# A change to a kernel

A Trainium2 kernel in Tile. Each change is traced through the code before it is run; then its result is given, and at the end why.

## The inputs

From the reference program:

~~~python
D_MODEL = 1024
BATCH = 1
SEQ = 2048
DEPTH = 1
HEAD_DIM = 64
N_Q_HEADS = 8
N_KV_HEADS = 2
Q_PER_KV = N_Q_HEADS // N_KV_HEADS
ATTN_WIDTH = N_Q_HEADS * HEAD_DIM
KV_WIDTH = N_KV_HEADS * HEAD_DIM
WINDOW = 128
ATTN_BLOCK = 128
ROPE_THETA = 10000.0
SSM_HEADS = 8
SSM_HEAD_DIM = 64
SSM_WIDTH = SSM_HEADS * SSM_HEAD_DIM
SSM_GROUPS = 2
HEADS_PER_GROUP = SSM_HEADS // SSM_GROUPS
D_STATE = 128
CONV_WIDTH = 4
CHUNK = 128
CONV_CH = SSM_WIDTH + 2 * SSM_GROUPS * D_STATE
MIX_WIDTH = ATTN_WIDTH + SSM_WIDTH
IN_PROJ = ATTN_WIDTH + 2 * KV_WIDTH + SSM_WIDTH + CONV_CH + SSM_HEADS
D_FF = -(-8 * D_MODEL // (3 * 256)) * 256
N_MOD = 6
EPS = 1e-6
kernel_name = "hymba_swa_sink_ssd_adaln_layer"
~~~

The reference program's inputs, by name, type and shape:

~~~text
x: float32 [1, 2048, 1024]
c: float32 [1, 1024]
positions: int32 [1, 2048]
w_ada: float32 [1, 1024, 6144]
b_ada: float32 [1, 6144]
norm1_w: float32 [1, 1024]
w_in: float32 [1, 1024, 2312]
conv_w: float32 [1, 4, 1024]
conv_b: float32 [1, 1024]
dt_bias: float32 [1, 8]
a_log: float32 [1, 8]
d_skip: float32 [1, 8]
attn_sinks: float32 [1, 8]
ssm_norm_w: float32 [1, 512]
w_out: float32 [1, 1024, 1024]
norm2_w: float32 [1, 1024]
w_gate_up: float32 [1, 1024, 5632]
w_down: float32 [1, 2816, 1024]
final_norm_w: float32 [1024]
~~~

## The kernel

This version passes the check below. Parts that the changes do not touch are left out, as marked.

~~~python
import math
from contextlib import ExitStack, nullcontext
import numpy as np
import concourse.bass as bass
import concourse.tile as tile
from concourse import mybir
from concourse.masks import make_identity
from concourse._compat import with_exitstack
F32 = mybir.dt.float32
F32R = mybir.dt.float32r
I32 = mybir.dt.int32
AF = mybir.ActivationFunctionType
ALU = mybir.AluOpType
P = 128
S = 2048
D = 1024
KT = D // P
T = 512
NB = S // T
NT = T // P
FF = 2816
NF = FF // P
G = 4
EPS = 1e-6
NEG = -1e30
RAW, SPLIT = 5, 6
TMP, M1, M2, M4 = 8, 3, 8, 4
MIX, RATIO_UP = 1.1, 0.64
HALF = 32
ROPE_THETA = 10000.0
# ... lines 31 to 33 left out
PI_IN = float(np.nextafter(np.float32(math.pi), np.float32(0)))
ROUND = 1.5 * 2.0 ** 23
@with_exitstack
def hymba_layer(ctx, tc, xT, crow, pos, wada, wadk, vecs, rows, wq, wkv, wz, wx, wo, wgu, wd4, wd2, outT):
    nc = tc.nc
    cst = ctx.enter_context(tc.tile_pool(name="cst", bufs=1))
    wt = ctx.enter_context(tc.tile_pool(name="wt", bufs=1))
    fw = ctx.enter_context(tc.tile_pool(name="fw", bufs=1))
    mixing, projecting, widening = ExitStack(), ExitStack(), ExitStack()
    sb = mixing.enter_context(tc.tile_pool(name="mix", bufs=1, side="right"))
    xp = widening.enter_context(tc.tile_pool(name="mxp", bufs=1))
    ip = projecting.enter_context(tc.tile_pool(name="inp", bufs=1, side="right"))
    pp = ctx.enter_context(tc.tile_pool(name="pp", bufs=1, space=bass.MemoryType.PSUM))
    dr = ctx.enter_context(tc.tile_pool(name="dr", bufs=1, space=bass.MemoryType.DRAM))
    def big(tag, bufs, dt=F32, pool=sb):
        return pool.tile([P, T], dt, name=tag, tag=tag, bufs=bufs)
    def pair(tag, bufs, dt=F32R, pool=sb):
        two = pool.tile([P, 2, T], dt, name=tag, tag=tag, bufs=bufs)
        return two[:, 0, :], two[:, 1, :]
    def bank(tag, bufs):
        return pp.tile([P, T], F32, name=tag, tag=tag, bufs=bufs)
    def dense():
        return bank("d", 4)
    def side_bank(i):
        return bank(("am", "at", "sm", "st")[i], 1)
    def tmp():
        return big("t", TMP, pool=fw)
    def sums(pool=fw):
        return big("acc", 1, pool=pool)
    class tiles:
        def __init__(self, pool, n1, n2, n4):
            self.pool, self.n1, self.n2, self.n4 = pool, n1, n2, n4
        def m1(self):
            return small([P, 2 * P], "m1", self.n1, pool=self.pool)
        def m2(self):
            return big("m2", self.n2, pool=self.pool)
        def m4(self):
            return self.pool.tile([P, 2, T], F32R, name="m4", tag="m4", bufs=self.n4)
    common, extra = tiles(sb, M1, M2, M4), tiles(xp, 3, 9, 4)
    def norm_bank():
        return dense()
    def small(shape, name, bufs=2, dt=F32, pool=sb):
        return pool.tile(shape, dt, name=name, tag=name, bufs=bufs)
    def const(shape, name, dt=F32, pool=sb):
        return pool.tile(shape, dt, name=name, tag=name, bufs=1)
# ... lines 79 to 90 left out
    ones = const([P, P], "ones", pool=cst)
# ... lines 92 to 103 left out
    for before in (amask[:, 0:P], amask[:, 2 * P:3 * P]):
# ... lines 105 to 116 left out
    def silu_c(i):
        cs, th = csil[:, i * T:(i + 1) * T], common.m2()
        nc.scalar.activation(th, cs, AF.Tanh, scale=0.5)
        nc.vector.scalar_tensor_tensor(cs, th, 1.0, cs, ALU.add, ALU.mult)
    def silu_columns():
        th = tmp()[:, 0:KT]
        nc.scalar.activation(th, ccol, AF.Tanh, scale=0.5)
        nc.vector.scalar_tensor_tensor(ccol, th, 1.0, ccol, ALU.add, ALU.mult)
    mod = const([P, 48], "mod", pool=cst)
    def ada(i, m):
        w = m().rearrange("p h t -> p (h t)").bitcast(F32)
        nc.sync.dma_start(w, wada[i])
        nc.vector.tensor_tensor_reduce(w, w, csil, 0.5, b_ada[:, i:i + 1], ALU.mult, ALU.add, mod[:, i:i + 1])
    def ada_loads(batch, ws):
        for w, src in zip(ws, wadk[batch]):
            nc.sync.dma_start(w.rearrange("p h t -> p (h t)"), src)
        return ws
    def ada_products(ws, out, ks):
        for k in ks:
            nc.tensor.matmul(out[0:1, :], ccol[:, k:k + 1], ws[k // 2][:, k % 2, :], start=k == 0, stop=k == KT - 1)
    def ada_columns(out, turned, d):
        line = tmp()[0:1, :]
        nc.scalar.copy(line, out[0:1, :])
        for j in range(4):
            nc.tensor.matmul(turned[:, 2 * j:2 * j + 2], line[:, j * P:(j + 1) * P], ones[0:1, 0:2], start=True, stop=True)
        got = turned[:, 0:8].rearrange("p (j k) -> p j k", k=2)[:, :, 0]
        for at, src in ((8 + d, got[:, 0:2]), (d, got[:, 2:4])):
            nc.vector.scalar_tensor_tensor(mod[:, at:at + 2], src, 0.5, b_ada[:, at:at + 2], ALU.mult, ALU.add)
        nc.vector.scalar_tensor_tensor(scl1[:, d:d + 2], mod[:, 8 + d:10 + d], 1.0, n1w[:, d:d + 2], ALU.add, ALU.mult)
    def ada_later(i):
        halves = [slice(0, T), slice(T, D)]
        ws = [big("aw", 2, pool=ip) for _ in halves]
        with tc.issue_after(last_fetched.ins):
            for w, hs in zip(ws, halves):
                nc.sync.dma_start(w, wada[i, :, hs])
        for _ in range(2):
            yield
        m, pt = mod[:, i:i + 1], small([P, 1], "part", 2, pool=ip)
        with tc.issue_after(first_done.ins):
            for w, hs, src, dst in zip(ws, halves, (b_ada[:, i:i + 1], pt), (pt, m)):
                nc.vector.tensor_tensor_reduce(w, w, csil[:, hs], 0.5, src, ALU.mult, ALU.add, dst)
        yield
# ... lines 159 to 165 left out
    def rope_tables(lo, hi):
        n = (hi - lo) * HALF
        def work():
            return common.m2()[:, 0:n]
# ... lines 170 to 174 left out
        for dst, turn in ((sin, 0.0), (cos, 0.25)):
# ... lines 176 to 181 left out
            nc.vector.scalar_tensor_tensor(r, k, -TWO_PI_3, r, ALU.mult, ALU.add)
            rope_tables.last = nc.vector.tensor_scalar(r, r, PI_IN, -PI_IN, ALU.min, ALU.max)
            angles.append((dst, r))
        for dst, r in angles:
            nc.scalar.activation(dst[:, lo:hi, :].rearrange("p t j -> p (t j)"), r, AF.Sin)
    def rsqrt(y, ms, n, eng=nc.vector, tag="rsq", pool=cst):
        scr = small([P, 3, n], tag, 1, pool=pool)
        a, b, xh = (scr[:, i, :] for i in range(3))
        nc.vector.tensor_scalar(a.bitcast(I32), ms.bitcast(I32), 1, None, ALU.logical_shift_right)
        nc.vector.tensor_scalar(y.bitcast(I32), a.bitcast(I32), -1.0, float(0x5F3759DF), ALU.mult, ALU.add)
        if eng is nc.gpsimd:
            eng.tensor_scalar(xh, ms, -0.5, 0.0, ALU.mult, ALU.add)
            for _ in range(3):
                eng.tensor_tensor(a, y, y, ALU.mult)
                eng.tensor_tensor(b, a, xh, ALU.mult)
                eng.tensor_scalar(a, b, 1.0, 1.5, ALU.mult, ALU.add)
                eng.tensor_tensor(y, a, y, ALU.mult)
            return
        for _ in range(3):
            nc.vector.tensor_tensor(a, y, y, ALU.mult)
            nc.vector.scalar_tensor_tensor(b, a, -0.5, ms, ALU.mult, ALU.mult)
            nc.vector.scalar_tensor_tensor(y, b, 1.5, y, ALU.add, ALU.mult)
    def split(x, into):
        hi, lo = into
        nc.scalar.activation(hi, x, AF.Copy)
        split.last = nc.vector.tensor_tensor(lo, x, hi.bitcast(F32), ALU.subtract)
        return hi, lo
    split_d = {}
    def weight(src, n, key, store, eng=nc.gpsimd):
        two = wt.tile([P, 2, 528], F32R, name="w", tag="w", bufs=SPLIT)
        hi, lo = two[:, 0, :n], two[:, 1, :n]
        if key in split_d:
            nc.sync.dma_start(two[:, :, :n].bitcast(F32), split_d[key])
            return hi, lo
        raw = wt.tile([P, 528], F32, name="raw", tag="raw", bufs=RAW)
        nc.sync.dma_start(raw[:, :n], src)
        nc.scalar.activation(hi, raw[:, :n], AF.Copy)
        eng.tensor_tensor(lo, raw[:, :n], hi.bitcast(F32), ALU.subtract)
        if store:
            split_d[key] = dr.tile([P, 2, n], F32, name="w_" + "_".join(str(k) for k in key))
            nc.sync.dma_start(split_d[key], two[:, :, :n].bitcast(F32))
        return hi, lo
    def mm3(out, ahi, alo, bhi, blo, first, last):
        nc.tensor.matmul(out, ahi, bhi, start=first, stop=False)
        nc.tensor.matmul(out, ahi, blo, start=False, stop=False)
        mm3.last = nc.tensor.matmul(out, alo, bhi, start=False, stop=last)
    def square_into(acc, x, first, eng=nc.gpsimd, tmp=tmp):
        if first:
            nc.scalar.activation(acc, x, AF.Square)
        else:
            sq = tmp()[:, 0:x.shape[1]]
            nc.scalar.activation(sq, x, AF.Square)
            eng.tensor_tensor(acc, acc, sq, ALU.add)
    def rstd(acc, eng=nc.vector, st=None):
        st, n = norm_bank() if st is None else st, acc.shape[1] // P
        for t in range(n):
            nc.tensor.matmul(st[:, 2 * t:2 * t + 2], acc[:, t * P:(t + 1) * P], ones[:, 0:2], start=True, stop=True)
        return root_of(st, n, eng)
    def root_of(st, n, eng=nc.vector):
        ms = small([P, NT], "ms", 1, pool=cst)[:, 0:n]
        nc.vector.tensor_scalar(ms, st[:, 0:2 * n].rearrange("p (t k) -> p t k", k=2)[:, :, 0], 1.0 / D, EPS,
                                ALU.mult, ALU.add)
        y = small([P, NT], "rstd", 5, pool=cst)[:, 0:n]
        rsqrt(y, ms, n, eng)
        return y
    def quick_root(st, n, pool):
        scr = small([P, 4, NT], "qr", 2, pool=pool)
        ms, root, y, a = (scr[:, i, 0:n] for i in range(4))
        nc.vector.tensor_scalar(ms, st[:, 0:2 * n].rearrange("p (t k) -> p t k", k=2)[:, :, 0], 1.0 / D, EPS,
                                ALU.mult, ALU.add)
        nc.scalar.activation(root, ms, AF.Sqrt)
        nc.vector.reciprocal(y, root)
        nc.vector.tensor_tensor(a, y, y, ALU.mult)
        nc.vector.scalar_tensor_tensor(a, a, -0.5, ms, ALU.mult, ALU.mult)
        nc.vector.scalar_tensor_tensor(y, a, 1.5, y, ALU.add, ALU.mult)
        return y
    def spread(y, eng=nc.vector, bc=None):
        dg, n = tmp(), y.shape[1]
        for t in range(n):
            spread.last = eng.tensor_scalar(dg[:, t * P:(t + 1) * P], ident, y[:, t:t + 1], 0.0, ALU.mult, ALU.add)
        bc = (norm_bank() if bc is None else bc)[:, 0:n * P]
        nc.tensor.matmul(bc, ones, dg[:, 0:n * P], start=True, stop=True)
        return bc
    def modulated(x, bc, scale, shift, into):
        h = tmp()
        nc.vector.scalar_tensor_tensor(h, x, scale, bc, ALU.mult, ALU.mult)
        hi, lo = into
        nc.scalar.activation(hi, h, AF.Identity, bias=shift)
        modulated.last = nc.vector.scalar_tensor_tensor(lo, h, shift, hi.bitcast(F32), ALU.add, ALU.subtract)
        return hi, lo
    def load_x(b, d):
        x = tmp()
        load_x.last = nc.sync.dma_start(x, xT[b, d])
        return x
    def halved(two):
        return two[:, 0, :], two[:, 1, :]
    taken = [0]
    def operand():
        group = taken[0] // 4 % 3
        taken[0] += 1
        return pair(f"hl{group}", 4, pool=xp if group == 2 else ip)
    def norm1(b, h):
        acc = sums()
        for d in range(KT):
            square_into(acc, load_x(b, d), d == 0)
        yield
        y = rstd(acc)
        yield
        bc = big("bc", 1, pool=xp)
        nc.scalar.copy(bc, spread(y))
        yield
        for d in range(KT):
            h.append(modulated(load_x(b, d), bc, scl1[:, d:d + 1], sh1[:, d:d + 1], operand()))
        yield
    q_d = [dr.tile([P, T], F32, name=f"q{t}") for t in range(S // P)]
    z_d = [dr.tile([P, T], F32, name=f"z{t}") for t in range(S // P)]
    kv_d = [dr.tile([P, 2 * P], F32, name=f"kv{t}") for t in range(S // P)]
    xs_d = [dr.tile([8, P, T], F32, name=f"xs{b}") for b in range(NB)]
    dt_of = {}
    def staged():
        return small([P, 256], "so", 6, pool=ip)
    def rope(dst, src, heads, gt, eng=nc.gpsimd):
        s4 = src.rearrange("p (h two j) -> p h two j", two=2, j=HALF)
        d4 = dst.rearrange("p (h two j) -> p h two j", two=2, j=HALF)
        tm = big("s", 3, pool=fw)[:, :heads * 64]
        t4 = tm.rearrange("p (h two j) -> p h two j", two=2, j=HALF)
        c = cos[:, gt, :].unsqueeze(1).broadcast_to([P, heads, HALF])
        s = sin[:, gt, :].unsqueeze(1).broadcast_to([P, heads, HALF])
        for i in range(2):
            nc.vector.tensor_tensor(d4[:, :, i, :], s4[:, :, i, :], c, ALU.mult)
            nc.vector.tensor_tensor(t4[:, :, i, :], s4[:, :, 1 - i, :], s, ALU.mult)
        for i, op in ((0, ALU.subtract), (1, ALU.add)):
            eng.tensor_tensor(d4[:, :, i, :], d4[:, :, i, :], t4[:, :, i, :], op)
    def tokens(b, h, name, srcs, n, toks, bank_of=lambda i: dense()):
        per = 2 if n == 256 else 1
        banks = [bank_of(i) for i in range(len(toks) // per)]
        plan = [(i, t, banks[i // per][:, i % per * n:i % per * n + n]) for i, t in enumerate(toks)]
        for kp in range(KT // 2):
            whi, wlo = weight(srcs[kp], 2 * n, (name, kp), b == (0 if name[0] == "z" else 1) and toks[-1] == NT - 1)
            for e in range(2):
                k, cs = 2 * kp + e, slice(e * n, (e + 1) * n)
                for i, t, out in plan:
                    ts = slice(t * P, (t + 1) * P)
                    mm3(out, h[k][0][:, ts], h[k][1][:, ts], whi[:, cs], wlo[:, cs],
                        k == 0 and i % per == 0, k == KT - 1 and i % per == per - 1)
            if kp < KT // 2 - 1 and (per == 2 or kp % 2):
                yield
        return [(t, out) for _, t, out in plan]
    def queries(b, h):
        yield from two_parts(b, h, "q", wq, lambda part, t, ps: query(b, part, t, ps))
    def query(b, part, t, ps):
        q = staged()
        rope(q, ps, 4, b * NT + t)
        nc.sync.dma_start(q_d[b * NT + t][:, part * 256:part * 256 + 256], q)
    def two_parts(b, h, name, src, done):
        store, banks = b == (0 if name == "z" else 1), [None, None]
        for kh in range(2):
            for part in range(2):
# ... lines 340 to 342 left out
                for kp in (2 * kh, 2 * kh + 1):
                    whi, wlo = weight(src[part][kp], 512, (f"{name}{part}", kp), store)
                    for e in range(2):
                        k, cs = 2 * kp + e, slice(e * 256, (e + 1) * 256)
                        for t, out in enumerate(outs):
                            ts = slice(t * P, (t + 1) * P)
                            mm3(out, h[k][0][:, ts], h[k][1][:, ts], whi[:, cs], wlo[:, cs],
                                k == 0 and t % 2 == 0, k == KT - 1 and t % 2 == 1)
                    if kp % 2 == 0:
                        yield
# ... lines 353 to 356 left out
    def first_columns(h):
        dt_of[0] = small([P, NT, 8], "dt", 3)
        qb, kb = [dense(), dense(), side_bank(2), side_bank(3)], [dense(), dense()]
        for k in range(KT):
            ws, e, ends = first_ws[k // 2], k % 2, (k == 0, k == KT - 1)
            cs, kvs = slice(e * 256, e * 256 + 256), slice(e * 264, e * 264 + 264)
            for t in range(NT):
                ts = slice(t * P, (t + 1) * P)
                for c in range(2):
                    mm3(qb[t][:, c * 256:c * 256 + 256], h[k][0][:, ts], h[k][1][:, ts], ws[c][0][:, cs], ws[c][1][:, cs],
# ... lines 367 to 377 left out
    def key_value(b, t, ps, eng=nc.gpsimd):
        kv = staged()
        rope(kv[:, 0:P], ps[:, 0:P], 2, b * NT + t, eng)
        nc.scalar.copy(kv[:, P:2 * P], ps[:, P:2 * P])
        nc.vector.tensor_tensor(dt_of[b][:, t, :], ps[:, 2 * P:2 * P + 8], dt_bias, ALU.add)
        nc.sync.dma_start(kv_d[b * NT + t], kv)
    def keys_values(b, h, halves=(0, 1), bank_of=lambda i: dense()):
        if b and 0 in halves:
            dt_of[b] = small([P, NT, 8], "dt", 3)
        for half in halves:
            for t, ps in (yield from tokens(b, h, "kv", wkv, 264, (2 * half, 2 * half + 1), bank_of)):
                key_value(b, t, ps)
            yield
# ... lines 391 to 415 left out
    def gated(b, h):
        def gate(part, t, ps):
            z, th = staged(), big("s", 3, pool=fw)[:, 0:256]
            nc.scalar.activation(th, ps, AF.Tanh, scale=0.5)
            nc.vector.scalar_tensor_tensor(z, th, 1.0, ps, ALU.add, ALU.mult)
            nc.sync.dma_start(z_d[b * NT + t][:, part * 256:part * 256 + 256], z)
        yield from two_parts(b, h, "z", wz, gate)
    spill = [dr.tile([8, P, T], F32, name=f"mix{b}") for b in range(NB)]
    mid = [dr.tile([8, P, T], F32, name=f"mid{b}") for b in range(NB)]
# ... lines 425 to 431 left out
        scr = tmp()
# ... lines 433 to 460 left out
    def bc64(v):
        return v.unsqueeze(2).broadcast_to([P, 8, 64])
    def by_head(x):
        return x.rearrange("p (h d) -> p h d", d=64)
# ... lines 465 to 482 left out
        def load(t):
            q, kv = m.m2(), m.m1()
            nc.sync.dma_start(kv, kv_d[b * NT + t])
            nc.sync.dma_start(q, q_d[b * NT + t])
            return q, kv
        held, nxt = None, load(0)
# ... lines 489 to 521 left out
    def load_values(kv, slot):
        v = kv[:, P:2 * P].rearrange("p (r d) -> p r d", d=64)
        vhi, vlo = (v_ring[:, at:at + 256].rearrange("p (r d) -> p r d", d=P)[:, :, 0:64]
                    for at in (slot * 192, (2 + slot) * 192))
        nc.scalar.copy(vhi, v)
        nc.gpsimd.tensor_tensor(vlo, v, vhi.bitcast(F32), ALU.subtract)
    def scores(m, st, qhi, qlo, slots, mask, pair_of):
        mx = st[:, 0, :]
        ns = len(slots)
        mask = mask.rearrange("p (s k) -> p s k", k=P)
        banks = [bank("am", 1), bank("at", 1)]
        for e in range(2):
            js = slice((2 * pair_of + e) * P, (2 * pair_of + e + 1) * P)
            for n, (q, h) in enumerate(((qhi, 0), (qhi, 1), (qlo, 0))):
                for r in range(2):
                    rs = slice(r * 64, (r + 1) * 64)
                    nc.tensor.matmul(banks[r][:, 2 * e * P:(2 * e + ns) * P], q[rs, js],
                                     k_ring[rs, h, 0:ns, :].rearrange("p s k -> p (s k)"), start=e == 0 and n == 0,
                                     stop=e == 1 and n == 2, skip_group_check=True)
        sms = []
        for e in range(2):
            sm = m.m2().rearrange("p (r s k) -> p r s k", r=2, k=P)
            for r in range(2):
                i = 2 * (2 * pair_of + e) + r
                sc = banks[r][:, 2 * e * P:(2 * e + ns) * P].rearrange("p (s k) -> p s k", k=P)
                nc.vector.tensor_tensor_reduce(sm[:, r, 0:ns, :], sc, mask, 1.0, sinks[:, i:i + 1],
                                               ALU.add, ALU.max, mx[:, i:i + 1])
            sms.append(sm)
        return sms
    def probabilities(st, sms, slots, pair_of):
        heads = range(4 * pair_of, 4 * pair_of + 4)
        mx, nm, den, es = (st[:, i, 4 * pair_of:4 * pair_of + 4] for i in range(4))
        ns = len(slots)
        nc.vector.tensor_scalar(nm, mx, -1.0, None, ALU.mult)
        nc.vector.tensor_tensor(es, sinks[:, 4 * pair_of:4 * pair_of + 4], nm, ALU.add)
        for e, i in enumerate(heads):
            sm = sms[i // 2][:, i % 2, 0:ns, :]
            nc.scalar.activation(sm, sm, AF.Exp, bias=nm[:, e:e + 1], accum_out=den[:, e:e + 1])
        nc.scalar.activation(es, es, AF.Exp)
        nc.vector.tensor_tensor(den, den, es, ALU.add)
        nc.vector.reciprocal(den, den)
        for e, i in enumerate(heads):
            sm = sms[i // 2][:, i % 2, 0:ns, :]
            nc.scalar.activation(sm, sm, AF.Copy, scale=den[:, e:e + 1])
    def transposed(sm, pT, ns, at):
        ps = bank(("am", "at")[at], 1)
        for s in range(ns):
            for r in range(2):
                nc.tensor.transpose(ps[:, (2 * s + r) * P:(2 * s + r + 1) * P], sm[:, r, s, :], ident)
        ps = ps[:, :2 * P * ns].rearrange("p (b k) -> p b k", k=P)
        hi, lo = (pT[i][:, 0:2 * ns, at, :] for i in range(2))
        nc.scalar.activation(hi, ps, AF.Copy)
        nc.vector.tensor_tensor(lo, ps, hi.bitcast(F32), ALU.subtract)
    def values(out, pT, slots, half):
        po = bank("am", 1)[:, 0:2 * P]
        for s, slot in enumerate(slots):
            for r in range(2):
                b = 2 * s + r
                vhi, vlo = (v_ring[:, at:at + P] for at in (slot * 192 + r * 64, (2 + slot) * 192 + r * 64))
                phi, plo = (pT[i][:, b].rearrange("p j q -> p (j q)") for i in range(2))
                mm3(po, vhi, vlo, phi, plo, b == 0, b == 2 * len(slots) - 1)
        nc.scalar.copy(out[:, half * 2 * P:(half + 1) * 2 * P], po)
    def ssds(b, stepping, m):
        def load(t):
            xl = m.m4().bitcast(F32).rearrange("p h t -> p (h t)").rearrange("p (c t) -> p c t", c=8)
            z, ts = m.m2(), slice(t * P, (t + 1) * P)
            nc.sync.dma_start(xl, xs_d[b][:, :, ts].rearrange("c p t -> p c t"))
            nc.sync.dma_start(z, z_d[b * NT + t])
            return [xl[:, c, :] for c in range(8)], z
# ... lines 591 to 595 left out
        def factors(t, g):
            hs, u = slice(4 * g, 4 * g + 4), m.m4()
            uhi, ulo = u[:, 0, :], u[:, 1, :]
            nc.vector.tensor_tensor(uhi.rearrange("p (h l) -> p h l", h=4), ub,
                                    ahi[:, t, hs].bitcast(F32).unsqueeze(2).broadcast_to([P, 4, P]), ALU.mult)
            nc.gpsimd.tensor_tensor(ulo.rearrange("p (h l) -> p h l", h=4), ub,
                                    alo[:, t, hs].unsqueeze(2).broadcast_to([P, 4, P]), ALU.mult)
            return uhi, ulo
        def decays(u, cbt):
            sg = bank("sm", 1)
            nc.tensor.matmul(sg, later_r, u[0], start=True, stop=False)
            nc.tensor.matmul(sg, later_r, u[1], start=False, stop=True)
            dm = m.m2()
            nc.scalar.activation(dm, sg, AF.Exp)
            d3 = dm.rearrange("p (h l) -> p h l", h=4)
            nc.vector.tensor_tensor(d3, d3, cbt.unsqueeze(1).broadcast_to([P, 4, P]), ALU.mult)
            return dm
        def turned(y, o, ts):
            ps = bank("st", 1)
            for c in range(4):
                nc.tensor.transpose(ps[:, c * P:(c + 1) * P], y[:, c * P:(c + 1) * P], ident)
            o3 = o.rearrange("p (c t) -> p c t", c=4)
            for c in range(4):
                nc.scalar.activation(o3[:, c, :], ps[:, c * P:(c + 1) * P], AF.Copy, scale=snw[:, c:c + 1])
            nc.sync.dma_start(dst[4:8, :, ts].rearrange("c p t -> p c t"), o3)
        for t in range(NT):
            ts = slice(t * P, (t + 1) * P)
            x, z = nxt
            ecs, edte, etot = (ex[:, i, t, :] for i in range(3))
            u = factors(t, 0)
            ps = bank("st", 1)
            for c in range(4):
                nc.tensor.transpose(ps[:, c * P:(c + 1) * P], x[c], ident)
            xdt, xsd, xdte = m.m2(), m.m2(), m.m2()
            nc.vector.tensor_tensor(by_head(xdt), by_head(ps), bc64(dt[:, t, :]), ALU.mult)
            nc.vector.tensor_tensor(by_head(xsd), by_head(ps), bc64(d_skip), ALU.mult)
            nc.gpsimd.tensor_tensor(by_head(xdte), by_head(xdt), bc64(edte), ALU.mult)
            ps = bank("sm", 1)
            for g in range(2):
                nc.tensor.matmul(ps[:, g * P:(g + 1) * P], x[4 + g], x[6 + g], start=True, stop=True)
            cbt = m.m1().rearrange("p (g l) -> p g l", g=2)
            nc.vector.tensor_tensor(cbt, ps[:, 0:2 * P].rearrange("p (g l) -> p g l", g=2),
                                    upper.unsqueeze(1).broadcast_to([P, 2, P]), ALU.mult)
            yield
            ps = bank("st", 1)
            for g in range(2):
                nc.tensor.transpose(ps[:, g * P:(g + 1) * P], x[4 + g], ident)
            btok = m.m1()
            nc.scalar.copy(btok, ps[:, 0:2 * P])
            ms = [decays(u, cbt[:, 0, :])]
            u = factors(t, 1)
            yield
            if out:
                turned(*out)
                yield
            ms.append(decays(u, cbt[:, 1, :]))
            if t + 1 < NT:
                nxt = load(t + 1)
            old = carry["state"]
            if old is not None:
                y = m.m2()
                yo = bank("st", 1)
                for g in range(2):
                    nc.tensor.matmul(yo[:, g * 256:(g + 1) * 256], x[6 + g], old[:, g * 256:(g + 1) * 256],
                                     start=True, stop=True)
                nc.vector.tensor_tensor(by_head(y), by_head(yo), bc64(ecs), ALU.mult)
                nc.gpsimd.tensor_tensor(y, y, xsd, ALU.add)
            else:
                y = xsd
            yield
            st = bank("st", 1)
            for g in range(2):
                nc.tensor.matmul(st[:, g * 256:(g + 1) * 256], btok[:, g * P:(g + 1) * P],
                                 xdte[:, g * 256:(g + 1) * 256], start=True, stop=True)
            new = big("state", 2)
            if old is not None:
                nc.gpsimd.tensor_tensor(by_head(new), by_head(old), bc64(etot), ALU.mult)
                nc.vector.tensor_tensor(new, new, st, ALU.add)
            else:
                nc.vector.tensor_copy(new, st)
            carry["state"] = new
            yield
            yd = bank("sm", 1)
            for h in range(8):
                nc.tensor.matmul(yd[:, h * 64:(h + 1) * 64], ms[h // 4][:, h % 4 * P:(h % 4 + 1) * P],
                                 xdt[:, h * 64:(h + 1) * 64], start=True, stop=True)
            nc.vector.tensor_tensor(y, y, yd, ALU.add)
            nc.vector.scalar_tensor_tensor(y, y, 0.5, z, ALU.mult, ALU.mult)
            ss = small([P, 2], "ss", 1)
            o = m.m2()
            for g in range(2):
                nc.scalar.activation(o[:, g * 256:(g + 1) * 256], y[:, g * 256:(g + 1) * 256], AF.Square,
                                     accum_out=ss[:, g:g + 1])
            nc.vector.tensor_scalar(ss, ss, 1.0 / 256, EPS, ALU.mult, ALU.add)
            rs = small([P, 2], "rs", 2)
            rsqrt(rs, ss, 2, nc.gpsimd, "rss", sb)
            for g in range(2):
                gs = slice(g * 256, (g + 1) * 256)
                nc.scalar.activation(y[:, gs], y[:, gs], AF.Copy, scale=rs[:, g:g + 1])
            out = (y, o, ts)
            yield
        yield
        turned(*out)
        yield
    def mixed(b, mix, cs, into):
        for c in cs:
            m = tmp()
            nc.sync.dma_start(m, spill[b][c])
            mix.append(split(m, into(c)))
    def out_proj(b, y_of, mix, bank_of, acc, norm=None, each=lambda c: None):
        for c in range(KT):
            ps = bank_of(c)
            for half in range(2):
# ... lines 709 to 711 left out
                for i in range(4):
                    k = 4 * half + i
                    ws = slice(i * P, (i + 1) * P)
                    mm3(ps, whi[:, ws], wlo[:, ws], mix[k][0], mix[k][1], k == 0, k == KT - 1)
            x = tmp()
            nc.sync.dma_start(x, xT[b, c])
            nc.vector.scalar_tensor_tensor(x, ps, gate1[:, c:c + 1], x, ALU.mult, ALU.add)
            nc.sync.dma_start(mid[b][c], x)
            square_into(acc, x, c == 0)
            each(c)
            yield
        def root():
            y_of[b] = rstd(acc, st=norm and norm())
        if norm is None:
            pending.append([4 if b else 9, root])
        else:
            for _ in range(2):
                yield
            root()
        yield
    act_d = [dr.tile([NF, 2, P, T], F32, name=f"act{s}") for s in range(2)]
    flip = [0]
    def lower(lo, x, hi):
        flip[0] += 1
        eng = nc.vector if flip[0] % 2 else nc.gpsimd
        eng.tensor_tensor(lo, x, hi.bitcast(F32), ALU.subtract)
    def halves(x, eng):
        two = wt.tile([P, 2, 528], F32R, name="w", tag="w", bufs=SPLIT)
        hi, lo = two[:, 0, 0:T], two[:, 1, 0:T]
        nc.scalar.activation(hi, x, AF.Copy)
        eng.tensor_tensor(lo, x, hi.bitcast(F32), ALU.subtract)
        return hi, lo
    def load_w(src):
        raw = wt.tile([P, 528], F32, name="raw", tag="raw", bufs=RAW)[:, 0:T]
        nc.sync.dma_start(raw, src)
        return raw
    def operand_tiles(ops, pool, names):
        for n in names:
            ops[n] = [pair("b", 4 * len(names), pool=pool) for _ in range(4)]
    def scaled(s, k, bc, which):
        h = {}
        for i, j in which:
            d = k + 4 * i
            x = h[i, j] = tmp()
            scaled.last = nc.sync.dma_start(x, mid[2 * s + j][d])
            nc.vector.scalar_tensor_tensor(x, x, scl2[:, d:d + 1], bc[j], ALU.mult, ALU.mult)
        return h
    def shifted(into, x, sh):
        hi, lo = into
        nc.scalar.activation(hi, x, AF.Identity, bias=sh)
        nc.vector.scalar_tensor_tensor(lo, x, sh, hi.bitcast(F32), ALU.add, ALU.subtract)
    def kept(into, x, eng=nc.gpsimd):
        hi, lo = into
        nc.scalar.activation(hi, x, AF.Copy)
        eng.tensor_tensor(lo, x, hi.bitcast(F32), ALU.subtract)
    def shift_of(k, i):
        return sh2[:, k + 4 * i:k + 4 * i + 1]
    def operands_first(s, ops, bc):
        for k in range(4):
            h = scaled(s, k, bc, ((0, 0), (1, 0)))
            shifted(ops["b11"][k], h[0, 0], shift_of(k, 0))
            shifted(ops["b21"][k], h[1, 0], shift_of(k, 1))
            yield
    def operands_between(s, ops, bc):
        for k in range(4):
            h = scaled(s, k, bc, ((0, 0), (0, 1)))
            nc.vector.tensor_tensor(h[0, 1], h[0, 1], h[0, 0], ALU.subtract)
            kept(ops["t1"][k], h[0, 1])
            yield
    raw_d = [[dr.tile([P, T], F32, name=f"raw_{n}{k}") for n in ("b22", "t3", "t2", "t4")] for k in range(4)]
    def sums_ahead(s, bc):
        for k in range(4):
            h = scaled(s, k, bc, ((1, 1), (0, 1), (0, 0), (1, 0)))
            t3, t2, t4 = h[0, 1], h[0, 0], h[1, 0]
            nc.vector.scalar_tensor_tensor(t3, h[1, 1], dsh[:, k:k + 1], h[0, 1], ALU.add, ALU.subtract)
            nc.vector.scalar_tensor_tensor(t2, h[0, 0], shift_of(k, 0), t3, ALU.add, ALU.add)
            nc.vector.scalar_tensor_tensor(t4, h[1, 0], shift_of(k, 1), t2, ALU.add, ALU.subtract)
            for to, x in zip(raw_d[k], (h[1, 1], t3, t2, t4)):
                nc.sync.dma_start(to, x)
            yield
    def operands_kept(ops):
        for k in range(4):
            got = []
            for n, src in zip(("t2", "t3", "b22", "t4"), (2, 1, 0, 3)):
                x = tmp()
                scaled.last = nc.sync.dma_start(x, raw_d[k][src])
                got.append((n, x))
            for n, x in got:
                if n == "b22":
                    shifted(ops[n][k], x, shift_of(k, 1))
                else:
                    kept(ops[n][k], x, nc.vector if n == "t2" else nc.gpsimd)
    def operands_last(s, ops, bc):
        for k in range(4):
            h = scaled(s, k, bc, ((1, 1), (0, 1), (0, 0), (1, 0)))
            shifted(ops["b22"][k], h[1, 1], shift_of(k, 1))
            t3, t1, t2, t4 = h[1, 1], h[0, 1], h[0, 0], h[1, 0]
# ... lines 809 to 818 left out
    def product(out, a, b, first, ks=range(4)):
        for k in ks:
            ks = slice(k * P, (k + 1) * P)
            ahi, alo = a[0][:, ks], a[1][:, ks]
            bhi, blo = b[k]
            nc.tensor.matmul(out, ahi, bhi, start=first and k == 0, stop=False, skip_group_check=True)
            nc.tensor.matmul(out, ahi, blo, start=False, stop=False, skip_group_check=True)
            mm3.last = nc.tensor.matmul(out, alo, bhi, start=False, stop=k == 3, skip_group_check=True)
    def quad(s, f, ops, banks, fresh, behind):
        with tc.issue_after(scaled.last.ins) if behind else nullcontext():
            a11, a21, a22, a12 = (load_w(wgu[f, u, half]) for u, half in ((0, 0), (1, 0), (1, 1), (0, 1)))
        w11 = halves(a11, nc.vector)
# ... lines 831 to 842 left out
        u2, u3, c22 = tmp(), tmp(), tmp()
        product(pa, w11, ops["b11"], True)
        nc.scalar.activation(u2, pa, AF.Copy)
        yield
# ... lines 847 to 850 left out
        yield
        product(pc, ws1, ops["t1"], True)
        nc.scalar.activation(c22, pc, AF.Copy)
        yield
        turns = ((pb, ws2, "t2", True), (pd, ws3, "t3", True), (pc, ws4, "b22", False), (pa, w22, "t4", True))
        if fresh:
            for k in range(4):
# ... lines 858 to 861 left out
        def turn(i):
            if not fresh:
                out, w, name, new = turns[i]
                product(out, w, ops[name], new)
# ... lines 866 to 878 left out
        yield
        turn(3)
        nc.vector.tensor_tensor(u3, u3, pa, ALU.add)
        nc.vector.tensor_tensor(g1, g1, u3, ALU.mult)
        nc.sync.dma_start(act_d[s][f, 0], g1)
        yield
    finish_of = {}
    acts_ahead = {}
    def acts(b, g, dn):
        got = []
        for i in range(G if g < 5 else NF - 5 * G):
            a = tmp()
            nc.sync.dma_start(a, act_d[b // 2][g * G + i, b % 2])
            hi, lo = pair("a", 8, pool=dn)
            nc.scalar.activation(hi, a, AF.Copy)
            lower(lo, a, hi)
            got.append((hi, lo))
        return got
    def down(b, dn, x_pool):
        x2 = []
        if b == NB - 1:
            first_root = small([P, 1], "first_root", 1, pool=x_pool)
        def residual():
            c = len(x2)
            x2.append(big("s", 3, pool=fw) if c < 3 and b == 0 else big("x2", 8, pool=x_pool))
            nc.sync.dma_start(x2[c], mid[b][c])
        order = (0, 1, 2, 3, 4, 5) if b == NB - 1 else (0, 1, 5, 2, 3, 4)
        for at_group, g in enumerate(order):
            n = G if g < 5 else NF - 5 * G
            act = acts_ahead.pop((b, g)) if (b, g) in acts_ahead else acts(b, g, dn)
            def next_tokens():
                if at_group < 5:
                    to = b, order[at_group + 1]
                elif b % 2 == 0:
                    to = b + 1, 0
                else:
                    return
                acts_ahead[to] = acts(*to, dn)
            acc = sums() if at_group == 5 and b < NB - 1 else None
            def columns(c, ts, w, at, sq=None):
                ps = dense()[:, ts]
                for i in range(n):
                    wc = slice(at + i * P, at + (i + 1) * P)
                    hi, lo = act[i]
                    mm3(ps, w[0][:, wc], w[1][:, wc], hi[:, ts], lo[:, ts], i == 0, i == n - 1)
                x = x2[c][:, ts]
                nc.vector.scalar_tensor_tensor(x, ps, gate2[:, c:c + 1], x, ALU.mult, ALU.add)
                if sq is not None and b < NB - 1:
                    square_into(sq[:, ts], x, c == 0, nc.gpsimd, tmp)
                elif sq is not None:
                    n2, m = big("s", 3, pool=fw)[:, 0:x.shape[1]], x.shape[1] // P
                    nc.scalar.activation(n2, x, AF.Square)
                    for t in range(m):
                        nc.tensor.matmul(sq[:, 2 * t:2 * t + 2], n2[:, t * P:(t + 1) * P], ones[:, 0:2],
                                         start=c == 0 and t == 0, stop=c == KT - 1 and t == m - 1,
                                         skip_group_check=True)
            def final(ts, acc, last=False):
                y = rstd(acc[:, ts], st=side_bank(2)) if b < NB - 1 else quick_root(acc, ts.stop // P - ts.start // P, x_pool)
                if b < NB - 1:
                    yield
                bc = spread(y, bc=side_bank(2 if last else 3))
                if b == NB - 1:
                    yield
                for d in range(KT):
                    x, o = x2[d][:, ts], tmp()[:, ts]
                    nc.vector.scalar_tensor_tensor(o, x, fw_[:, d:d + 1], bc, ALU.mult, ALU.mult)
                    (nc.scalar if last and d % 2 else nc.sync).dma_start(outT[b, d][:, ts], o)
                    if b == NB - 1:
                        yield
                yield
            whole = slice(0, T)
            if g < 5:
                for c in range(KT):
                    if at_group == 0:
                        residual()
                    if at_group == 3 and c == 0 and b == NB - 1:
                        nc.scalar.activation(first_root, act[0][0][:, 0:1].bitcast(F32), AF.Sqrt, scale=0.0)
                    columns(c, whole, halves(load_w(wd4[g, c]), nc.gpsimd if c % 2 else nc.vector), 0, acc)
                    if at_group == 0 and c in (0, 2):
                        norm_of_block_before(b)
                    if c == 3:
                        next_tokens()
                    yield
                if acc is not None:
                    finish_of[b] = final(whole, acc)
                continue
            ws = [halves(load_w(wd2[c]), nc.gpsimd if c % 2 else nc.vector) for c in range(4)]
            if b < NB - 1:
                for c in range(KT):
                    columns(c, whole, ws[c // 2], c % 2 * n * P)
                    if c == 3:
                        next_tokens()
                    yield
                continue
            with tc.manual_schedule(engines={mybir.EngineType.DVE}):
                ends = []
                for part, ts in enumerate((slice(0, T // 2), slice(T // 2, T))):
                    acc = side_bank(part)
                    ends.append(final(ts, acc, part == 1))
                    for c in range(KT):
                        columns(c, ts, ws[c // 2], c % 2 * n * P, acc)
                        if part and c == 2:
                            next(ends[0])
                        yield
                for i in range(KT // 2):
                    next(ends[0])
                next(ends[1])
                drain(ends[0])
                drain(ends[1])
    def norm_of_block_before(b):
        if b - 1 in finish_of:
            with tc.issue_after(mm3.last.ins):
                next(finish_of[b - 1], None)
    def drain(side):
        for _ in side:
            pass
    def opening():
        acc, h, x0 = tmp(), [], []
        for d in range(KT):
            x = extra.m2()
            x0.append(x)
            nc.sync.dma_start(x, xT[0, d])
        nc.vector.tensor_copy(posf, posi)
        silu_columns()
        for i in range(2):
            silu_c(i)
        for d in range(KT):
            square_into(acc, x0[d], d == 0, nc.vector)
        def fetched(kp):
            raws = [wt.tile([P, 528], F32, name="raw", tag="raw", bufs=RAW)[:, 0:n] for n in (T, T, 528)]
            for raw, src in zip(raws, (wq[0][kp], wq[1][kp], wkv[kp])):
                fetched.last = nc.sync.dma_start(raw, src)
            return raws
        def rows_of(d, tile):
            got = [tile().rearrange("p h t -> p (h t)").bitcast(F32) for _ in range(2)]
            for w, i in zip(got, (8 + d, d)):
                nc.sync.dma_start(w, wada[i])
            return got
        def reduced(i, w):
            nc.vector.tensor_tensor_reduce(w, w, csil, 0.5, b_ada[:, i:i + 1], ALU.mult, ALU.add, mod[:, i:i + 1])
        def scale_of(d):
            nc.vector.scalar_tensor_tensor(scl1[:, d:d + 1], mod[:, 8 + d:9 + d], 1.0, n1w[:, d:d + 1],
                                           ALU.add, ALU.mult)
        def vectors(d, rows):
            reduced(8 + d, rows[0])
            reduced(d, rows[1])
            scale_of(d)
        def pair_ready(kp, raws):
            ds, ws, xs = (2 * kp, 2 * kp + 1), [], []
            for raw in raws:
                two = wt.tile([P, 2, 528], F32R, name="w", tag="w", bufs=SPLIT)
                ws.append((two[:, 0, 0:raw.shape[1]], two[:, 1, 0:raw.shape[1]]))
            for i in range(2):
                nc.scalar.activation(ws[i][0], raws[i], AF.Copy)
            for d in ds:
                x = tmp()
                nc.vector.scalar_tensor_tensor(x, x0[d], scl1[:, d:d + 1], bc, ALU.mult, ALU.mult)
                h.append(operand())
                nc.scalar.activation(h[d][0], x, AF.Identity, bias=sh1[:, d:d + 1])
                xs.append(x)
            nc.scalar.activation(ws[2][0], raws[2], AF.Copy)
            for i, d in enumerate(ds):
                nc.vector.tensor_tensor(ws[i][1], raws[i], ws[i][0].bitcast(F32), ALU.subtract)
                nc.vector.scalar_tensor_tensor(h[d][1], xs[i], sh1[:, d:d + 1], h[d][0].bitcast(F32), ALU.add, ALU.subtract)
            nc.gpsimd.tensor_tensor(ws[2][1], raws[2], ws[2][0].bitcast(F32), ALU.subtract)
            first_ws.append(ws)
        rows0, rows1 = rows_of(0, common.m4), rows_of(1, common.m4)
        raws = [fetched(0)]
        spare = []
        for _ in range(4):
            taken[0] += 1
            spare.append(ip.tile([P, 2, T], F32R, name="hl0", tag="hl0", bufs=4).bitcast(F32))
        first = ada_loads(0, spare)
        rows4, rows5 = rows_of(4, extra.m4), rows_of(5, extra.m4)
        reduced(8, rows0[0])
        st, line = side_bank(1), side_bank(0)
        for t in range(NT):
            nc.tensor.matmul(st[:, 2 * t:2 * t + 2], acc[:, t * P:(t + 1) * P], ones[:, 0:2], start=True, stop=True)
        reduced(0, rows0[1])
        scale_of(0)
        bc = spread(root_of(st, NT), bc=side_bank(1))
        ada_products(first, line, range(8))
        vectors(1, rows1)
# ... lines 1062 to 1067 left out
        vectors(5, rows5)
        ada_columns(line, side_bank(0), 2)
        next(main)
        pair_ready(1, raws[1])
# ... lines 1072 to 1083 left out
        rope_tables(0, NT)
        return h, main, fetched.last
    first_ws = []
    with tc.manual_schedule(engines={mybir.EngineType.PE, mybir.EngineType.DVE, mybir.EngineType.SP,
                                     mybir.EngineType.Activation}):
        h, main, last_fetched = opening()
        first_done = rope_tables.last
    nc.scalar.activation(neg_a, a_log, AF.Exp)
    nc.vector.tensor_scalar(neg_a, neg_a, -1.0, None, ALU.mult)
    nc.vector.tensor_scalar(vec[:, 72:112], vec[:, 72:112], 0.5, None, ALU.mult)
    def rest_of_ada():
        for i in (*range(16, 24), *range(32, 40), *range(24, 32), *range(40, 48)):
            yield from ada_later(i)
            if i == 39:
                nc.vector.scalar_tensor_tensor(scl2, mod[:, 32:40], 1.0, n2w, ALU.add, ALU.mult)
            if i == 31:
                nc.vector.tensor_tensor(dsh, sh2[:, 4:8], sh2[:, 0:4], ALU.subtract)
        nc.vector.tensor_scalar(gate2, gate2, 0.5, None, ALU.mult)
# ... lines 1102 to 1115 left out
    def beside(main, ratio):
        for i, _ in enumerate(main):
            yield i
            tick(ratio)
    def run(main, ratio):
        drain(beside(main, ratio))
    def finish(last):
        while last in sides:
            if next(sides[0], sides) is sides:
                sides.pop(0)
    def both(*gens):
        live = list(gens)
        while live:
            for g in list(live):
                if next(g, g) is g:
                    live.remove(g)
                else:
                    yield
    stepping = {}
    def prepared(b):
        stepping[b] = steps(b)
        next(stepping[b])
    def norm_ahead(b, at):
        h = []
        g = norm1(b, h)
        next(g)
        pending.extend([[n, lambda: next(g)] for n in at])
        return h
    def take(g, n):
        for _ in range(n):
            next(g)
    with tc.manual_schedule(engines={mybir.EngineType.PE}):
# ... lines 1148 to 1198 left out
        bp = early.enter_context(tc.tile_pool(name="b0", bufs=1, reuse_waits="tile"))
# ... lines 1200 to 1220 left out
    def quads(s, ops, banks, behind, before_last=None):
        for f in range(NF):
            if before_last and f == NF - 1:
                before_last()
            yield from quad(s, f, ops, banks(f), f == 0, f == behind)
    bp = early.enter_context(tc.tile_pool(name="b0l", bufs=1, reuse_waits="tile"))
# ... lines 1227 to 1236 left out
    op = outputs.enter_context(tc.tile_pool(name="op", bufs=1, side="right", reuse_waits="tile"))
    mixes, ops = {2: [], 3: []}, {}
    def output(b, each=lambda c: None):
        yield from out_proj(b, y_of, mixes[b], lambda c: side_bank(c % 2), sums(op), lambda: side_bank(2), each)
    def loaded(b, c):
        mixed(b, mixes[b], (c,), lambda c: pair("mo", 11, pool=op))
    def first_output():
        for c in range(KT):
            loaded(2, c)
            if c % 2:
                yield
        yield from output(2, lambda c: loaded(3, c - 5) if c > 4 else None)
    def second_output():
        for c in range(3, KT):
            loaded(3, c)
            if c % 2:
                yield
        yield from output(3)
    def first_operands():
        bc = big("bc", 1, pool=op)
        nc.scalar.copy(bc, spread(y_of[2], bc=side_bank(3)))
        yield from operands_first(1, ops, [bc])
    def last_operands():
        bcs = [spread(y_of[2 + j], bc=side_bank(j)) for j in range(2)]
        yield from operands_last(1, ops, bcs)
# ... lines 1262 to 1264 left out
    dn = ctx.enter_context(tc.tile_pool(name="dn", bufs=1, reuse_waits="tile"))
    with tc.tile_pool(name="b1", bufs=1, reuse_waits="tile") as bp, ExitStack() as late:
        operand_tiles(ops, bp, ("b11", "b21"))
        sides.extend([second_output(), first_operands()])
        last = None
        for b in range(2):
            for _ in beside(down(b, dn, dn), 0.3 if last else 0.55):
                if not sides and last is None:
                    outputs.close()
                    bp = late.enter_context(tc.tile_pool(name="b1l", bufs=1, reuse_waits="tile"))
# ... lines 1275 to 1278 left out
        def next_acts():
            acts_ahead[2, 0] = acts(2, 0, dn)
# ... lines 1281 to 1284 left out
    x3 = ctx.enter_context(tc.tile_pool(name="x3", bufs=1, reuse_waits="tile"))
    drain(down(3, dn, x3))
_OUTS = [((1, S, D), "float32")]
# ... lines 1288 to 1306 left out
    def moving(m, n):
        return m.reshape(4, 2, P, -1, n).transpose(3, 0, 2, 1, 4).reshape(-1, 4, P, 2 * n)
# ... lines 1309 to 1311 left out
    def chunks(m, n):
        return m.reshape(2, 4, P, n, P).transpose(3, 0, 2, 1, 4).reshape(n, 2, P, 512)
# ... lines 1314 to 1323 left out
def build(nc, arrays):
    args = [nc.dram_tensor(f"in_{n}_dram", v.shape, mybir.dt.from_np(v.dtype), kind="ExternalInput").ap()
            for n, v in arrays.items()]
    out = nc.dram_tensor("out_0_dram", (NB, KT, P, T), F32, kind="ExternalOutput").ap()
    with tile.TileContext(nc, schedule_with_timeline_sim=True) as tc:
        hymba_layer(tc, *args, out)
def kernel(**inputs):
    import concourse.bacc as _bacc
    from concourse.bass_utils import run_bass_kernel_spmd as _run
    arrays = _layout(**{k: np.asarray(v) for k, v in inputs.items()})
    nc = _bacc.Bacc("TRN2", target_bir_lowering=False, num_devices=1, dynamic_dma_scratch_size=1024)
    build(nc, arrays)
    r = _run(nc, [{f"in_{n}_dram": v for n, v in arrays.items()}], core_ids=[0])
    got = r.results[0]["out_0_dram"]
    return np.ascontiguousarray(got.transpose(0, 3, 1, 2)).reshape(1, S, D)
~~~

## The check

Each version is built for the chip and then run in the instruction-level simulator with its race detector on. The run must end, and the outputs must be finite and agree with the reference within bounds. A version can fail by a data race, a semaphore race, a deadlock, NaN or inf, wrong values, a read of memory that it has not written, or a refusal by the build. The simulator fills memory that was never written with NaN and refuses most reads of bytes that still belong to an earlier tile. Tile gives a tile its slot at its first write; tiles of one tag take their slots in the order in which the code first writes them, while other ready work may be reordered; a deadlock over slots is found when the kernel is built. The race detector takes semaphore waits and drains, with what follows from them, as order. Queue order serves between TensorE's matmuls and transposes, except in the row-tile case below; on another engine it does not order a compute instruction's write after an earlier compute instruction's read, whatever the distance. It also counts as data races, when nothing orders them, two engines on one PSUM bank and 32-partition quadrant, reads included; two matmuls from different row tiles of one tiling mode into one bank and quadrant; and two Pool instructions in which different Q7 cores both read or both write the same 16 partitions, the cores being counted from each operand's start partition. A wait on an engine's compute instruction covers its earlier compute instructions. Most reads of SBUF or PSUM bytes last written under another tensor's name are refused, padding included.

## Change 1, to the kernel above

~~~diff
--- before.py
+++ after.py
@@ -244,11 +244,10 @@
         y = small([P, NT], "rstd", 5, pool=cst)[:, 0:n]
         rsqrt(y, ms, n, eng)
         return y
-    def quick_root(st, n, pool):
-        scr = small([P, 4, NT], "qr", 2, pool=pool)
-        ms, root, y, a = (scr[:, i, 0:n] for i in range(4))
-        nc.vector.tensor_scalar(ms, st[:, 0:2 * n].rearrange("p (t k) -> p t k", k=2)[:, :, 0], 1.0 / D, EPS,
-                                ALU.mult, ALU.add)
+    def quick_root(total, pool):
+        scr = small([P, 4, T // 2], "qr", 2, pool=pool)
+        ms, root, y, a = (scr[:, i, :] for i in range(4))
+        nc.vector.tensor_scalar(ms, total, 1.0 / D, EPS, ALU.mult, ALU.add)
         nc.scalar.activation(root, ms, AF.Sqrt)
         nc.vector.reciprocal(y, root)
         nc.vector.tensor_tensor(a, y, y, ALU.mult)
@@ -645,16 +644,16 @@
             ms = [decays(u, cbt[:, 0, :])]
             u = factors(t, 1)
             yield
-            if out:
-                turned(*out)
-                yield
             ms.append(decays(u, cbt[:, 1, :]))
             if t + 1 < NT:
                 nxt = load(t + 1)
+            if out:
+                yield
+                turned(*out)
             old = carry["state"]
             if old is not None:
                 y = m.m2()
-                yo = bank("st", 1)
+                yo = bank("sm", 1)
                 for g in range(2):
                     nc.tensor.matmul(yo[:, g * 256:(g + 1) * 256], x[6 + g], old[:, g * 256:(g + 1) * 256],
                                      start=True, stop=True)
@@ -915,7 +914,7 @@
                     return
                 acts_ahead[to] = acts(*to, dn)
             acc = sums() if at_group == 5 and b < NB - 1 else None
-            def columns(c, ts, w, at, sq=None):
+            def columns(c, ts, w, at, sq=None, kept_sq=None):
                 ps = dense()[:, ts]
                 for i in range(n):
                     wc = slice(at + i * P, at + (i + 1) * P)
@@ -927,17 +926,23 @@
                     square_into(sq[:, ts], x, c == 0, nc.gpsimd, tmp)
                 elif sq is not None:
                     n2, m = big("s", 3, pool=fw)[:, 0:x.shape[1]], x.shape[1] // P
+                    if c == 0:
+                        nc.scalar.activation(kept_sq, x, AF.Square)
+                        return
                     nc.scalar.activation(n2, x, AF.Square)
-                    for t in range(m):
-                        nc.tensor.matmul(sq[:, 2 * t:2 * t + 2], n2[:, t * P:(t + 1) * P], ones[:, 0:2],
-                                         start=c == 0 and t == 0, stop=c == KT - 1 and t == m - 1,
-                                         skip_group_check=True)
+                    if c < KT - 2:
+                        nc.gpsimd.tensor_tensor(kept_sq, kept_sq, n2, ALU.add)
+                        return
+                    summed = (kept_sq, n2) if c == KT - 2 else (n2,)
+                    for x2_ in summed:
+                        nc.tensor.matmul(sq[:, 0:x.shape[1]], ones, x2_, start=x2_ is kept_sq, stop=c == KT - 1)
             def final(ts, acc, last=False):
-                y = rstd(acc[:, ts], st=side_bank(2)) if b < NB - 1 else quick_root(acc, ts.stop // P - ts.start // P, x_pool)
                 if b < NB - 1:
+                    y = rstd(acc[:, ts], st=side_bank(2))
                     yield
-                bc = spread(y, bc=side_bank(2 if last else 3))
-                if b == NB - 1:
+                    bc = spread(y, bc=side_bank(2 if last else 3))
+                else:
+                    bc = quick_root(acc[:, 0:T // 2], x_pool)
                     yield
                 for d in range(KT):
                     x, o = x2[d][:, ts], tmp()[:, ts]
@@ -975,8 +980,9 @@
                 for part, ts in enumerate((slice(0, T // 2), slice(T // 2, T))):
                     acc = side_bank(part)
                     ends.append(final(ts, acc, part == 1))
+                    kept_sq = small([P, T // 2], "kept_sq", 2, pool=x_pool)
                     for c in range(KT):
-                        columns(c, ts, ws[c // 2], c % 2 * n * P, acc)
+                        columns(c, ts, ws[c // 2], c % 2 * n * P, acc, kept_sq)
                         if part and c == 2:
                             next(ends[0])
                         yield
~~~

### Trace

1. Hunks in diff order.
- `quick_root(total, pool)`: tag "qr" grows from [P, 4, 4] to [P, 4, 256] fp32, bufs 2. `total` is a [P, 256] PSUM view.
- `ssds`: `turned(*out)` moves below `decays(u, cbt[:, 1, :])` and `nxt = load(t + 1)`, with its yield now in front of it. `yo` moves from bank "st" to "sm".
- `columns`: new argument `kept_sq`. For the last block, squares go to `kept_sq`, GpSimd sums them, and matmuls with `ones` fill `sq[:, 0:256]`.
- `final`: the last block takes `bc` straight from `quick_root`; `spread` and side banks 2 and 3 drop out there.
- Loop: a new [P, 256] tile "kept_sq", bufs 2, in `x_pool`.

2. `quick_root`. Does the first instruction read a legal, fully written operand? `tensor_scalar(ms, total, 1.0 / D, EPS, ...)` reads one PSUM tensor, `acc[:, 0:T // 2]`. The matmuls write `sq[:, 0:x.shape[1]]` with x of 256 columns, so columns 0:256 are written for both parts, although part 1 has ts = 256:512. The other operands are rows of `scr`, each written before it is read: ms, root, y, a. VectorE may take one PSUM tensor input by the Trainium skill's PSUM page, and here there is only one. Legal.

3. Arithmetic. root = sqrt(ms), y = 1/root, a = y·y, a = (-0.5·a)·ms, y = (a + 1.5)·y. This is the old Newton step on a wider row. The old route made a per-token column and spread it by a diagonal matmul. The new one has `ones` as a 128×128 stationary operand, so out[i, j] is the sum over p of n2[p, j], the same in every partition. With 8 channel tiles that is the sum over all 1024 channels for token j, broadcast. `final` multiplies x, `fw_` and bc, with x and bc both [P, 256]. Values agree.

4. `columns` by hand, part 0.
- c = 0: ScalarE squares x into `kept_sq` and returns. `n2` was requested from tag "s" but is never written; a slot is given at first write, so it holds none.
- c = 1 to 5: n2 is written by ScalarE, then `nc.gpsimd.tensor_tensor(kept_sq, kept_sq, n2, ALU.add)`.
- c = 6: `summed = (kept_sq, n2)`. The first matmul has start True since `x2_ is kept_sq` compares the same object; the second has start False.
- c = 7: only n2, start False, stop True.
Terms counted: 0 to 5 in `kept_sq`, then 6 and 7, eight in all.

5. Is the accumulation group sound? One start per part, covering columns 0:256 of bank "am" (part 0) or "at" (part 1), 1024 B of a 2 KiB bank. The other matmuls between c = 6 and c = 7 go to `dense()` banks, so no other start clears these bits. All three matmuls write the same bytes, so Tile's write-after-write tracking keeps their order, although PE is not manual here. `skip_group_check=True` is dropped; now one region is opened once and closed once. Closed.

6. GpSimd operands: `kept_sq` and `n2` are SBUF fp32 starting at partition 0, so each Q7 core touches only its own 16 partitions. The in-place adds follow the ScalarE write and one another by Tile's dependencies. GpSimd touches no PSUM here. The PE read at c = 6 follows the last add by the same tracking.

7. Slots of "kept_sq", "qr" and "s". Two parts, two slots of "kept_sq", two `quick_root` calls, two of "qr". `next(ends[0])` at part 1, c = 2 reaches `quick_root`; part 0's c = 7 matmul is already in the code, so `acc` is complete. DVE's manual order puts those operations after the c = 2 update, and their inputs need no later DVE work. Tag "s" has 3 slots, each n2 released by GpSimd or PE. bc of part 0 stays live while part 1's is made, in the other "qr" slot. No cycle.

8. Space: "qr" goes to 2 × 4096 B and "kept_sq" adds 2 × 1024 B, about 10 KiB per partition in `x3`. With "x2" at 8 × 2048 B, `x3` is about 26 KiB. It opens after "b1" closes, and "b1" alone held eight pairs of 4096 B, 32 KiB, behind the same `dn`. The growth fits where "b1" stood.

9. `ssds` banks. "sm" sequence per trip: cbt, decays 0, decays 1, yo, yd. "st": x transposes, btok, turned, st. Does yo in "sm" meet an open user? decays 1 is read by the Exp into dm; yo waits for that read. yd waits for `nc.vector.tensor_tensor(by_head(y), by_head(yo), ...)`. No "sm" tile here is held across a yield with its reader still to be coded. Tile orders the engines per bank. Closed.

10. `ssds` "m2" slots, a middle trip with `old` set. Live before `turned`: z(t), y(t-1), o(t-1), xdt, xsd, xdte, dm0, dm1 = 8. `load(t + 1)` then asks for a ninth. Does that hang? With the 9 slots of `extra` it fits. With the 8 of `common`, the z load waits until y(t-1) is released, which needs only `turned`'s transposes. Those read y(t-1) and write "st", whose last reader is the btok copy; neither depends on z(t+1). The code has decays 1 before them, and dm1 already holds the eighth slot. Then y(t) can take the slot of o(t-1) after its store. Resolves.

11. Could another generator asking "m2" from the same `m` run in the new yield between `load(t + 1)` and `turned`? Its tile would queue behind z(t+1), and its PE work would precede the transposes in manual order; that would be a cycle. `steps` and `tick` are left out, so the pairing of `attentions` and `ssds` with `common` and `extra` is not shown. Two separate tile sets being defined, plus `both`, fits each generator having its own, but the printed lines do not settle it.

12. First and last trips. t = 0: `out` is unset, so no yield and no `turned`, as before. t = 3: no load; `turned` for t = 2 comes in trip, and the final `turned(*out)` after the loop handles t = 3. Yields per trip keep their number. "m4": xl(t), u0, u1, xl(t+1) is four, and `turned` holds none. "m1" is untouched.

13. Weighing. The sums, group flags, operands and space close. The riskiest access is the z load of `load(t + 1)` with y(t-1) and o(t-1) still held; `turned`'s transposes release y(t-1) without needing it. A slot deadlock through an unseen sharing of "m2" is the only leftover possibility, and it rests on lines not shown. The forecast is a pass.

Verdict before the run: it passes the check (chance of passing: 71 in 100).

### Result

The version passed the check.

## Why change 1 passed

A near version deadlocked:

~~~text
DeadlockException: Deadlock detected!
Tile qr_22131 (needed by I-22132, InstTensorScalarPtr from kernel.py::250) is waiting for a slot of tag 'qr' (without tag= or offset=, a tile's tag is its name) of pool 'x3' (bufs=1); all of that tag's slots are held by qr_22056.
If the tiles on a line above must be live at the same time, raise bufs= for their tag or give some of them another tag.
  line 1341, in kernel: build(nc, arrays)
  line 1334, in build: with tile.TileContext(nc, schedule_with_timeline_sim=True) as tc:
~~~

From that version to this one:

~~~diff
--- before.py
+++ after.py
@@ -246,5 +246,5 @@
         return y
     def quick_root(total, pool):
-        scr = small([P, 4, T // 2], "qr", 1, pool=pool)
+        scr = small([P, 4, T // 2], "qr", 2, pool=pool)
         ms, root, y, a = (scr[:, i, :] for i in range(4))
         nc.vector.tensor_scalar(ms, total, 1.0 / D, EPS, ALU.mult, ALU.add)
~~~

The place that could most easily have broken is the pair of "qr" tiles in the last block. `quick_root` returns `y`, a row of `scr`, as before, but `final` now reads it as `bc` for all eight `d`.

Under `tc.manual_schedule` DVE keeps code order. Part 0's `quick_root` is reached by `next(ends[0])` at `c == 2`. After the loop, `for i in range(KT // 2): next(ends[0])` emits `d` 0 to 3. Then `next(ends[1])` starts part 1's `quick_root`, and only `drain(ends[0])` emits `d` 4 to 7. So part 0's tile still has four readers to come when part 1's `tensor_scalar(ms, total, ...)` first writes its own.

`small([P, 4, T // 2], "qr", 2, pool=pool)` gives both a slot. With 1, the `InstTensorScalarPtr` I-22132 needs the slot of `qr_22056`, whose remaining readers stand behind it in the fixed DVE order. The message names the tile, the tag and the holder; the blocked readers follow from the code. The rule, a slot taken at first write and held until the last access, is Tile's.

On a chip. No chip run of this version is shown, and a pass in the simulator leaves that open.

The trace in hindsight. The forecast was right. Step 7 decided it: part 0's `bc` stays live while part 1's is made, "in the other "qr" slot". The near version, differing only in that count, deadlocked there.

Recounted: "qr" 2 × 4096 B, "kept_sq" 2 × 1024 B, eight channel tiles summed, eight "m2" tiles live before `turned`.

Step 11 rested on left-out lines (`steps`, `tick`, the pairing of tile sets); the build's success settles that this schedule has no "m2" cycle. Step 13 named the z load as the riskiest access. The run that failed shows the "qr" pair to be tight as well: one slot fewer does not fit.

To carry over. When a helper returns a view of its own scratch tile and that view gains later readers, count the results alive together in the coded order of interleaved generators; under a manual schedule on the engine that both reads them and first writes the next one, `bufs` must cover them all.
